# A change to a kernel

A Trainium2 kernel in raw Bass. Each change is traced through the code before it is run; then its result is given, and at the end why.

## The inputs

From the reference program:

~~~python
D_MODEL = 1024
BATCH = 1
SEQ = 1024
DEPTH = 1
ATT_HEADS = 16
ATT_HEAD_DIM = 64
KV_LATENT = 128
IDX_HEADS = 8
IDX_DIM = 64
TOPK_MAX = 256
Q_BLOCK = 128
REL_BUCKETS = 32
REL_MAX_DIST = 128
SSM_INNER = 2 * D_MODEL
SSM_HEAD_DIM = 64
SSM_HEADS = SSM_INNER // SSM_HEAD_DIM
SSM_GROUPS = 4
SSM_HEADS_PER_GROUP = SSM_HEADS // SSM_GROUPS
SSM_STATE = 128
SSM_CONV = 4
SSM_CHUNK = 128
SSM_XBC = SSM_INNER + 2 * SSM_GROUPS * SSM_STATE
FFN_DIM = 2816
FFN_CONV = 3
EPS = 1e-6
IN_SPLITS = (
    ATT_HEADS * ATT_HEAD_DIM,
    KV_LATENT,
    IDX_HEADS * IDX_DIM,
    IDX_DIM,
    IDX_HEADS,
    SSM_INNER,
    SSM_XBC,
    SSM_HEADS,
    D_MODEL,
    D_MODEL,
)
IN_COLS = sum(IN_SPLITS)
MEM_TOKENS = 256
ROPE_THETA = 10000.0
RMS_EPS = 1e-6
NEG_INF = -1e30
MLA_HEADS = 8
Q_LORA = 256
KV_LORA = 128
MLA_NOPE = 64
MLA_ROPE = 32
MLA_QK = MLA_NOPE + MLA_ROPE
MLA_V = 64
MLA_W = MLA_HEADS * MLA_V
DIFF_HEADS = 4
DIFF_D = 32
DIFF_V = 2 * DIFF_D
MEM_HEADS = 4
def setup_inputs(seed=0):
    out = dict(first_inputs(seed))
    for name, value in second_inputs(seed + 1).items():
        if name != "x":
            out[name + "_2"] = value
    return out
def setup_inputs(seed=0):
    import zlib
    import numpy as np
    out = dict(_drawn_inputs(seed))
    spreads = {}
    factors = {'kv_norm': 5.002,
     'conv_ssm_b': 6.474,
     'conv_ffn_b': 7.479,
     'norm_g_2': 8.0,
     'mla_q_norm_g_2': 8.0,
     'mla_kv_norm_g_2': 8.0,
     'mla_qn_g_2': 8.0,
     'mla_kn_g_2': 8.0,
     'diff_qn_g_2': 8.0,
     'diff_kn_g_2': 8.0,
     'diff_lambda_2': 3.97,
     'diff_subln_g_2': 8.0,
     'mem_norm_g_2': 8.0,
     'mem_qn_g_2': 8.0,
     'mem_kn_g_2': 8.0}
    for name, (base, spread) in spreads.items():
        noise = np.random.default_rng([zlib.crc32(name.encode()), seed]).standard_normal(out[name].shape)
        drawn = base * np.exp(spread * noise) if base else spread * noise
        out[name] = __import__('jax').numpy.asarray(drawn.astype(out[name].dtype))
    for name, factor in factors.items():
        out[name] = (out[name] * factor).astype(out[name].dtype)
    return out
~~~

## The kernel

This version passes the check below. Parts that the changes do not touch are left out, as marked.

~~~python
import math
from contextlib import ExitStack
import numpy as np
import concourse.bass as bass
from concourse import mybir
F32 = mybir.dt.float32
BF16 = mybir.dt.bfloat16
I32 = mybir.dt.int32
F32R = mybir.dt.float32r
ALU = mybir.AluOpType
ACT = mybir.ActivationFunctionType
AX = mybir.AxisListType
P = 128
S = 1024
D = 1024
TT = S // P
KT = D // P
EPS = 1e-6
HEADS, HD = 16, 64
LAT = 128
# ... lines 21 to 27 left out
FFN = 2816
FT = FFN // P
XT = (INNER + 2 * GROUPS * 128) // P
# ... lines 31 to 33 left out
MEMT = 256
MLAH, NOPE, ROPE, MQK = 8, 64, 32, 96
# ... lines 36 to 53 left out
def hybrid_two_blocks(nc, t):
    ctx = ExitStack()
    with ctx:
        def sb(name, shape, dt=F32):
            return ctx.enter_context(nc.sbuf_tensor(name, shape, dt))
        def sem(name):
            return ctx.enter_context(nc.semaphore(name))
# ... lines 61 to 63 left out
        def rounded(off):
            if off not in rounded_tiles:
                rounded_tiles[off] = nc.alloc_sbuf_tensor_at(f"rounded{off}", [P, Kf], F32R,
                                                             offset=arena_at + int(off * Kf) * 4)
            return rounded_tiles[off][:, :]
        def at(off, *shape):
            o, n = int(off * Kf), int(np.prod(shape))
            v = arena[:, o:o + n]
            if len(shape) == 2:
                v = v.rearrange("p (a b) -> p a b", b=shape[1])
            if len(shape) == 3:
                v = v.rearrange("p (a b c) -> p a b c", b=shape[1], c=shape[2])
            return v
# ... lines 77 to 79 left out
        after = scan[:, 1, :]
# ... lines 81 to 84 left out
        cols = sb("cols", [P, 4, P])
# ... lines 86 to 97 left out
        head_gain = sb("head_gain", [P, 2])
# ... lines 99 to 101 left out
        sub_gain, head_pair = rows[:, 352:353], rows[:, 354:356]
# ... lines 103 to 115 left out
        hT_d = dram("hT_d", [P, KT * S])
# ... lines 117 to 128 left out
        tile_of, before = {}, {}
        ALL, FOR_SCORES, FOR_TURNED, FOR_SUMS = (0, 8), (0, 4), (4, 7), (7, 8)
        def bank(name, n=1, ring=ALL):
            lo, hi = ring
            b = turn.get(ring, lo)
            b = b if b + n <= hi else lo
            turn[ring] = b + n if b + n < hi else lo
            before[name] = owner[b:b + n]
            used[b] += 1
            owner[b:b + n] = [(b, used[b])] * n
            tile_of[name] = (b, used[b], n)
            return psum_of(name)
        def psum_of(name):
            b, _, n = tile_of[name]
            return psum[:, b, :] if n == 1 else psum[:, b:b + n, :].rearrange("p a b -> p (a b)")
        def full(name):
            return filled[tile_of[name][0]]
        def completed(name):
            return filled[tile_of[name][0]], tile_of[name][1]
        def empty(name):
            return evacuated[tile_of[name][0]]
        def written(name):
            return evacuated[tile_of[name][0]], tile_of[name][1] + 1
        def vacated(name, k=0):
            b, count = before[name][k]
            return evacuated[b], count + 1
# ... lines 155 to 160 left out
        spent_by = {}
# ... lines 162 to 178 left out
        def loaded(name):
            i, count = weights[name]
            return wslot_in[i], count
        def weight_at(name, n):
            base = at(slot_at(weights[name][0]), Kf)
            return base[:, 0:(Kf // n) * n].rearrange("p (a b) -> p a b", b=n)
# ... lines 185 to 193 left out
        def w_cols(name, w, k0, kn, lo, n, gate=0, split=False):
            weight(name, [(kn, n, 0, n, w[:, k0:k0 + kn, lo:lo + n])], gate, split)
        def w_wide(name, w, kn, lo, n, gate=0, split=False):
# ... lines 197 to 221 left out
        for half in range(2):
# ... lines 223 to 238 left out
        for c, (lo, n) in enumerate(IN2):
# ... lines 240 to 257 left out
        exp_ready = sem("exp_ready")
# ... lines 259 to 264 stand in the diff
        attT_out = sem("attT_out")
# ... lines 266 to 279 left out
        rows_spent = sem("rows_spent")
# ... lines 281 to 286 stand in the diff
        nf_in = sem("nf_in")
        x3_out = sem("x3_out")
        pos_in = sem("pos_in")
        dn_spent = sem("dn_spent")
# ... lines 291 to 294 left out
        sq_ready = sem("sq_ready")
# ... lines 296 to 302 stand in the diff
        hT = at(0, KT, S)
        x_tok = at(8, TT, D)
        hs = at(16, 2, D)
        qT = at(8, KT, S)
        attT = qT
        zbuf = at(37.5, 4, 512)
        qiT, kiT = at(18, 4, S), at(22, S)
        ckvT = at(24, LAT * TT)
# ... lines 311 to 332 left out
        kshi, kslo = [[rounded(16 + 2 * n + m) for n in range(2)] for m in range(2)]
        qstack = [rounded(20 + n) for n in range(2)]
        uk_twice = [at(23.625 + 0.125 * n, P) for n in range(2)]
# ... lines 336 to 360 left out
        x1, x1E = at(0, TT, D), at(16, TT, D)
        hsE, junkE = at(24, 2, D), at(40, D)
        h2T = at(8, KT, S)
        h2hi, h2lo = [[rounded(off + k) for k in range(KT)] for off in (0, 8)]
# ... lines 365 to 372 stand in the diff
        h3hi, h3lo = [[rounded(off + k) for k in range(KT)] for off in (0, 16)]
        hs3, junkG = at(38, 2, D), at(24, D)
        pA, pB, zT = at(8, TT, 416), at(24, TT, 1024), at(32, KT, S)
        trigT = [at(13 + 0.125 * n, TT, 16) for n in range(5)]
        invf, posf, pos_i = at(13.75, 16), at(13.8125, TT), at(13.875, TT).bitcast(I32)
        lamv = at(14, 4, 32)
# ... lines 379 to 383 left out
        qtok, ktok = [[at(off, 768) for off in offs] for offs in ((46.5, 48, 8), (47.25, 11.25, 8.75))]
        krot, kr_mean = dtbuf[:, :, 1, :], stat[:, 226:234]
        htmp = at(48.75, 256)
        probs2 = [at(off, S) for off in (47, 48, 8, 9, 10, 11)] + [at(off, S) for off in range(8)]
# ... lines 388 to 394 stand in the diff
            stat_n[name] = len(stat_n) + 1
# ... lines 396 to 432 left out
        def down_step(c, k):
            return c * (FT - 1) + k + 1
# ... lines 435 to 443 left out
        def chunks(n):
            return [(lo, min(n, lo + 512)) for lo in range(0, n, 512)]
        def unit(ph, i, nk, q, k, v, **more):
            return dict(ph=ph, i=i, nk=nk, q=q, k=k, v=v, **more)
        units1 = []
# ... lines 449 to 456 left out
        N1, N_MLA = len(units1), MLAH * TT
        subs2 = []
        for h in range(MLAH):
            for i in range(TT):
                subs2.append(unit(
                    "m", i, i + 1, qTm[0:MQK, h, i * P:(i + 1) * P],
                    lambda lo, hi, h=h: kTm[0:MQK, h, lo:hi],
                    lambda b, h=h: vM[:, b, (h // 2) * P:(h // 2 + 1) * P], h=h, mask=strip[:, (7 - i) * P:S]))
        for h in range(DH // 2):
            for i in range(TT):
                for m in (2 * h, 2 * h + 1):
                    r, j = 32 * (m % 4), m // 4
                    subs2.append(unit(
                        "d", i, i + 1, pB[r:r + 32, i, j * P:(j + 1) * P],
                        lambda lo, hi, r=r, j=j: pB[r:r + 32, lo // P:hi // P, 256 + j * P:256 + (j + 1) * P],
# ... lines 472 to 484 left out
        blocks2 = [n for n, u in enumerate(subs2) if not first_map(u)]
        subs4 = [n for n, u in enumerate(subs2) if u["ph"] == "e"]
        sweeps2 = [n for n in blocks2 if subs2[n]["i"] % 4 == 3]
        T_LAG, PV_LAG = 5, 7
# ... lines 489 to 498 stand in the diff
        def held_by(s):
            return s - 6 if 6 <= s < N_MLA else s - 8 if s >= N_MLA + 8 else None
# ... lines 501 to 504 left out
        summed_at = {n + PV_LAG: n for n in sweeps2}
# ... lines 506 to 511 stand in the diff
            eng.drain()
            eng.sem_inc(phase_done, 1)
        @block.tensor
        def _(pe):
            def mm(out, lhsT, rhs, start=True, stop=True):
                return pe.matmul(out, lhsT, rhs, start=start, stop=stop)
# ... lines 518 to 520 left out
            def four(name, blocks, ring=ALL):
                out = bank(name, 1, ring)
                pe.wait_ge(*vacated(name))
# ... lines 524 to 560 stand in the diff
                pe.wait_ge(*vacated(name))
                pe.wait_ge(*vacated(name, 1))
                n = 0
                for wn in wnames:
                    wh, wl = parts_at(wn, P)
                    for k in range(8):
                        if key is not None:
                            pe.wait_ge(*parts((key, n0 + n)))
# ... lines 569 to 574 stand in the diff
                    spent_by[wn] = completed(name)
            rows_step = [0]
            def token_rows_parts(name, n, kn, xhigh, xlow, key=None):
                outs = [bank((*name, tt)) for tt in range(TT)]
                for tt in range(TT):
                    pe.wait_ge(*vacated((*name, tt)))
                for k in range(kn):
# ... lines 582 to 584 left out
                    if key is not None:
                        pe.wait_ge(*parts((key, k)))
                    for tt in range(TT):
                        here = slice(tt * P, (tt + 1) * P)
# ... lines 589 to 601 left out
            pe.wait_ge(*vacated("cols"))
            for m, r in enumerate(COL_ROWS):
                last = tr(out[:, m * P:m * P + r], row_stage[0:r, m, :])
            last.then_inc(full("cols"), 1)
            out = bank("bias")
            pe.wait_ge(*vacated("bias"))
            mm(out[0:HEADS, 0:384], relb[0:BUCKETS, :], onehot[0:BUCKETS, :]).then_inc(full("bias"), 1)
            def norm_tiles(key, src, n0, tiles, before=None):
                for tt in tiles:
# ... lines 611 to 623 stand in the diff
            for tt in range(TT):
                out = bank(("c", tt))
                pe.wait_ge(*vacated(("c", tt)))
                for k in range(KT):
                    last = mm(out[:, 0:C_N], hT[:, k, tt * P:(tt + 1) * P], wc[k], k == 0, k == KT - 1)
                last.then_inc(full(("c", tt)), 1)
            for k in (0, 4):
                spent_by[("c", k)] = completed(("c", TT - 1))
            for half in range(2):
                pe.wait_ge(*written(("ki", half)))
            for j in range(4):
                pe.wait_ge(*written(("qi", j, 1)))
            for i in range(2, TT):
                for h in range(IDXH):
                    r, nk = 64 * (h % 2), (i + 1) * P
                    out = bank(("ix", i, h), 1 if nk <= 512 else 2)
                    pe.wait_ge(*vacated(("ix", i, h)))
# ... lines 641 to 643 left out
                    last.then_inc(full(("ix", i, h)), 1)
# ... lines 645 to 647 left out
            for wn, key in (("w_uk", "ukT"), ("w_uv", "uvT")):
                pe.wait_ge(*loaded(wn))
# ... lines 650 to 657 left out
            for g in range(2):
                for j in range(KT):
# ... lines 660 to 682 stand in the diff
                        pe.wait_ge(stack_ready, u["h"] + 1)
                    out = bank(name, 1 if u["nk"] <= 4 else 2, FOR_SCORES)
                    pe.wait_ge(*vacated(name))
                    pe.wait_ge(*vacated(name, -1))
                    for lo, hi in chunks(u["nk"] * P):
                        k_high, k_low = u["k"](lo, hi)
# ... lines 689 to 694 stand in the diff
                    probs = probs1[n % len(probs1)]
                    pe.wait_ge(probs_ready, n + 1)
                    for grp in range(last_group(u) + 1):
                        four(("T", n, grp), [probs[:, b * P:(b + 1) * P] for b in range(4 * grp, min(4 * grp + 4, u["nk"]))],
                             FOR_TURNED)
                if s in summing_at1:
# ... lines 701 to 703 left out
                    if b0 == 0:
# ... lines 705 to 708 left out
                        pe.wait_ge(*vacated(name))
# ... lines 710 to 721 left out
            def ssd_front(c):
                here = slice(c * P, (c + 1) * P)
# ... lines 724 to 778 left out
            pe.wait_ge(phase_done, 4 * 4)
# ... lines 780 to 787 left out
            norm_tiles("h2", hsE, TT, range(TT))
            for tt in range(TT):
                for half in range(2):
                    pe.wait_ge(*written(("h2", tt, half)))
# ... lines 792 to 798 stand in the diff
                for tt in range(2):
                    for half in range(2):
                        pe.wait_ge(*written(("mx", tt, half)))
                for k in range(0, 8, 2):
                    pe.wait_ge(*loaded(("mem", k)))
                ws = [weight_at(("mem", k), 512) for k in range(0, 8, 2)]
                for tt in range(2):
                    out = bank(("mem", tt))
                    pe.wait_ge(*vacated(("mem", tt)))
                    for k in range(KT):
                        last = mm(out, memT[:, k, tt * P:(tt + 1) * P], ws[k // 2][:, k % 2, :], k == 0, k == KT - 1)
                    last.then_inc(full(("mem", tt)), 1)
                for k in range(0, 8, 2):
                    spent_by[("mem", k)] = completed(("mem", 1))
            for c in range(2):
# ... lines 814 to 816 left out
                for k in range(FT):
# ... lines 818 to 822 left out
                    for tt in range(TT):
                        here = slice(tt * P, (tt + 1) * P)
# ... lines 825 to 887 left out
            for s in range(STEPS2):
# ... lines 889 to 908 left out
                if s in summed_at:
# ... lines 910 to 915 left out
                    pe.wait_ge(*vacated(name))
# ... lines 917 to 920 left out
                    last.then_inc(full(name), 1)
                for j in range(2):
                    if s == pair_end[j] + 2:
                        pe.wait_ge(sub_squared, j + 1)
                        out = bank(("ss", j))
                        pe.wait_ge(*vacated(("ss", j)))
                        for tt in range(TT):
                            last = mm(out[:, 2 * tt:2 * tt + 2], odsq[:, j, tt * P:(tt + 1) * P], head_pair)
                        last.then_inc(full(("ss", j)), 1)
                    if s == pair_end[j] + 8:
                        pe.wait_ge(sub_spread, j + 1)
# ... lines 932 to 938 stand in the diff
        def _(sp):
# ... lines 940 to 951 left out
            for name, dst in ROWS:
                src = t[name]
                n = src.shape[-1]
                sp.dma_start(dst, bass.AP(src.tensor, src.offset, [[0, P], [1, n]])).then_inc(rows_in, 16)
# ... lines 956 to 999 left out
        def _(pool):
# ... lines 1001 to 1006 left out
            def split_weights(*names):
                for name in names:
                    n = 416 if name[0] == ("in2", 0) else P
                    raw = weight_at(name, n)
                    high_part, low_part = parts_at(name, n)
# ... lines 1012 to 1035 left out
            split_weights(*[("gate", g, j) for g in range(2) for j in range(KT)])
            end_phase(pool)
# ... lines 1038 to 1044 stand in the diff
                    split_weights(("x", h // 4 - 1))
            end_phase(pool)
            split_weights(*[("x", j) for j in range(3, XT)])
            end_phase(pool)
            pool.wait_ge(phase_done, 4 * 3)
# ... lines 1050 to 1123 left out
        def _(act):
            def copy(out, name, src=None, func=ACT.Copy, scale=1.0):
                act.wait_ge(*completed(name))
                src = psum_of(name) if src is None else src
                act.activation(out, src, func, scale=scale).then_inc(empty(name), 1)
            def high_part(out, src):
                return act.activation(out, src, ACT.Copy).then_inc(high_made, 1)
            def square_sum(name, src, junk, k=None):
                act.drain()
                ins = act.activation(junk, src, ACT.Square, accum_out=stat_of(name, k))
                return ins
            def scale_tile(name, key, src, buf, tt, first=False):
                if not first and tt >= 2:
                    act.wait_ge(*completed((key, tt - 2, 1)))
# ... lines 1138 to 1143 stand in the diff
                    act.wait_ge(x_in[n], 16)
# ... lines 1145 to 1161 stand in the diff
            n = 0
            for i in range(2, TT):
                for h in range(IDXH):
                    if n >= 2:
                        act.wait_ge(relu_used, n - 1)
                    nk = (i + 1) * P
# ... lines 1168 to 1205 left out
                    act.activation(dtmp[0], dtmp[2], ACT.Ln).then_inc(dt_steps, 1)
            for s in gate_out:
# ... lines 1208 to 1219 stand in the diff
                    name, h = sweep_of(u), u["h"]
                    here = slice(512 * (u["i"] // 4), 512 * (u["i"] // 4) + 512)
                    half = slice(64 * (h % 2), 64 * (h % 2) + 64)
                    copy(attT[half, h // 2, here], name, psum_of(name)[half, :])
# ... lines 1224 to 1226 left out
                if s in turned_at1:
                    n = turned_at1[s]
                    u = units1[n]
                    if u["i"] % 4 == 0 and u["h"]:
                        act.wait_ge(*completed(("PV", "a", u["h"] - 1, u["i"] // 4)))
                    for grp in range(last_group(u) + 1):
                        name = ("T", n, grp)
                        m = min(4, u["nk"] - 4 * grp)
                        step_ = PT_STEP if 4 * grp >= 4 * (u["i"] // 4) else 512
# ... lines 1236 to 1243 stand in the diff
                    p = probs1[s % len(probs1)][:, 0:u["nk"] * P]
                    act.activation(p, p, ACT.Exp, scale=-1.0, bias=negmax[:, s % 4:s % 4 + 1],
                                   accum_out=rsum[:, s % 8:s % 8 + 1]).then_inc(exp_ready, 1)
                if s in split_at1:
# ... lines 1248 to 1317 left out
            for n in range(TT + 1):
                if n < TT:
                    act.wait_ge(*written(("o", 1, n)))
                    square_sum(("h2", n), x1E[:, n, :], junkE).then_inc(squared, 1)
                    act.dma_start(x1_d[:, n * D:(n + 1) * D], x1E[:, n, :]).then_inc(x1_out, 16)
# ... lines 1323 to 1327 left out
            for k in range(KT):
                high_part(h2hi[k], h2T[:, k, :])
            for j in range(FT):
# ... lines 1331 to 1345 stand in the diff
                    act.drain()
                if k == 14:
# ... lines 1348 to 1365 stand in the diff
                if k >= 2:
                    act.wait_ge(dn_spent, down_step(1, k - 2))
                high_part(act_parts[1][k % 2][0], actT[:, k, :])
# ... lines 1369 to 1374 stand in the diff
                    act.activation(trigT[4], trigT[1], ACT.Sin, scale=0.5)
                    act.activation(lam[:, 2:4], lam[:, 0:2], ACT.Exp).then_inc(trig, 1)
            copy(kmT.rearrange("p a b -> p (a b)"), ("kmT",))
            act.wait_ge(*completed(("dn", 1, TT - 1)))
            for n in range(TT + 3):
# ... lines 1380 to 1382 left out
                if 2 <= n < TT + 2:
                    act.wait_ge(resid, n - 1)
                    act.dma_start(x3_d[:, (n - 2) * D:(n - 1) * D], x1[:, n - 2, :]).then_inc(x3_out, 16)
# ... lines 1386 to 1443 left out
            for s in range(STEPS2):
                if s in turned_at:
# ... lines 1446 to 1450 left out
                    here = slice((u["i"] % 4) * P, (u["i"] % 4 + 1) * P)
# ... lines 1452 to 1459 left out
                if s < len(subs2):
                    u, g = subs2[s], N1 + s
                    p = probs2[probs_slot(s)][:, 0:u["nk"] * P]
                    if u["ph"] == "e":
# ... lines 1464 to 1467 left out
                        for n in range(4):
                            ins = act.activation(p[:, n * MEMT:(n + 1) * MEMT], psum_of(("S", g))[:, n * MEMT:(n + 1) * MEMT],
# ... lines 1470 to 1472 left out
                        act.sem_inc(empty(("S", g)), 1)
# ... lines 1474 to 1478 left out
                for j in range(2):
# ... lines 1480 to 1490 stand in the diff
                return dve.tensor_tensor(out=out, in0=a, in1=b, op=op)
# ... lines 1492 to 1498 left out
            def with_gain(key, dst, m, col, tiles):
                for tt in tiles:
                    for half in range(2):
                        dve.wait_ge(*completed((key, tt, half)))
                        src = psum_of((key, tt, half)).rearrange("p (a b) -> p a b", b=P)
                        g = cols[:, m, col + 4 * half:col + 4 * half + 4]
                        tt_(dst[:, 4 * half:4 * half + 4, tt * P:(tt + 1) * P], src, bc(g, P), ALU.mult).then_inc(empty((key, tt, half)), 1)
            def low_part(name, out, src, high_part):
                dve.wait_ge(*high(name))
                return tt_(out, src, high_part.bitcast(F32), ALU.subtract).then_inc(parts_made, 1)
# ... lines 1509 to 1512 left out
            for m, r in enumerate(COL_ROWS):
                ins = dve.tensor_copy(cols[:, m, 0:r], src[:, m * P:m * P + r])
# ... lines 1515 to 1588 left out
            dve.drain()
# ... lines 1590 to 1603 stand in the diff
                    dve.tensor_copy(v[:, 4 * half:4 * half + 4, tt * P:(tt + 1) * P],
                                    psum_of(("v", tt, half)).rearrange("p (a b) -> p a b", b=P)).then_inc(empty(("v", tt, half)), 1)
            dve.wait_ge(bias_in, 16)
            for s in range(STEPS1):
# ... lines 1608 to 1615 left out
                if s < N1:
# ... lines 1617 to 1624 left out
                    if held >= 0:
                        dve.wait_ge(*completed(("T", held, last_group(units1[held]))))
# ... lines 1627 to 1636 stand in the diff
            for j in range(XT):
                dve.wait_ge(*completed(("xc", j)))
                a, u = xbc_at(j), psum_of(("xc", j))
                dve.tensor_scalar(a, u, cols[:, 0, 3 * XT + j:3 * XT + j + 1],
                                  cols[:, 0, CONV * XT + j:CONV * XT + j + 1], ALU.mult, ALU.add)
                for m in (2, 1, 0):
                    dve.drain()
                    ins = stt(a[:, 3 - m:S], u[:, 0:S - 3 + m], cols[:, 0, m * XT + j:m * XT + j + 1], a[:, 3 - m:S],
                              ALU.mult, ALU.add)
                ins.then_inc(empty(("xc", j)), 1)
            end_phase(dve)
            dve.wait_ge(phase_done, 4 * 3)
# ... lines 1649 to 1736 left out
            def add_to(x, key, c, tt):
                part = x[:, tt, c * 512:(c + 1) * 512]
                dve.wait_ge(*completed((key, c, tt)))
                tt_(part, part, psum_of((key, c, tt)), ALU.add).then_inc(empty((key, c, tt)), 1)
# ... lines 1741 to 1752 left out
            for k in range(KT):
                low_part(("h2", k), h2lo[k], h2T[:, k, :], h2hi[k])
# ... lines 1755 to 1764 stand in the diff
                    dve.drain()
                    if name[0] == "ug" and j >= 1:
                        gate_times_value(j - 1)
                    for m in (1, 0):
                        if m == 0:
                            dve.drain()
                        ins = stt(a[:, 2 - m:S], u[:, 0:S - 2 + m], cols[:, 2, 44 * m + ch:44 * m + ch + 1], a[:, 2 - m:S],
                                  ALU.mult, ALU.add)
                    ins.then_inc(empty(name), 1)
# ... lines 1774 to 1780 stand in the diff
                    for tt in range(2):
                        dve.wait_ge(squared, squared_n[("mem", tt)])
                        mean(("mem", tt), D)
# ... lines 1784 to 1787 left out
            for k in range(2):
                hi, lo = act_parts[1][k % 2]
# ... lines 1790 to 1803 left out
            for tt in range(2):
                ins = tt_(km[:, tt], km[:, tt], bc(r_mkn, 4, 1), ALU.mult)
# ... lines 1806 to 1975 left out
            for s in range(STEPS2):
# ... lines 1977 to 2013 left out
                if s < len(subs2):
# ... lines 2015 to 2021 left out
                    else:
                        if held is not None and not first_map(subs2[held]):
                            dve.wait_ge(*completed(("T", N1 + held, last_group(subs2[held]))))
                        dve.tensor_tensor_reduce(
                            out=probs2[probs_slot(s)][:, 0:w], in0=psum_of(name)[:, 0:w], in1=u["mask"], scale=1.0, scalar=3e38,
                            op0=ALU.add, op1=ALU.min, accum_out=negmax[:, s % 4:s % 4 + 1]).then_inc(empty(name), 1)
                for j in range(2):
                    sums = stat_of(("sub", j))
                    if s == pair_end[j] + 3:
                        dve.wait_ge(*completed(("ss", j)))
                        dve.tensor_copy(sums, psum_of(("ss", j))[:, 0:2 * TT]).then_inc(empty(("ss", j)), 1)
# ... lines 2033 to 2038 left out
                    if s == pair_end[j] + 9:
                        for half in range(2):
                            name, here = ("sr", j, half), slice(512 * half, 512 * half + 512)
                            dve.wait_ge(*completed(name))
# ... lines 2043 to 2053 stand in the diff
                    add_to(xo, "o2", c, tt)
_INS = ["x", "rel_bias", "norm_mix", "w_in", "kv_norm", "w_uk", "w_uv", "conv_ssm_w", "conv_ssm_b", "dt_bias",
        "a_log", "d_skip", "ssm_norm", "w_att_out", "w_ssm_out", "w_out", "norm_ffn", "w_ffn_up", "conv_ffn_w",
        "conv_ffn_b", "w_ffn_down", "norm_final", "mem_2", "positions_2", "norm_g_2", "w_in_2", "mla_q_norm_g_2",
# ... lines 2058 to 2071 left out
~~~

## The check

Each version is built for the chip and then run in the instruction-level simulator with its race detector on. The run must end, and the outputs must be finite and agree with the reference within bounds. A version can fail by a data race, a semaphore race, a deadlock, NaN or inf, wrong values, a read of memory that it has not written, or a refusal by the build. The simulator fills memory that was never written with NaN and refuses most reads of bytes that still belong to an earlier tile.

## Change 1, to the kernel above

~~~diff
--- before.py
+++ after.py
@@ -259,6 +259,7 @@
         probs_ready = sem("probs_ready")
         sub_squared = sem("sub_squared")
         sub_spread = sem("sub_spread")
+        sub_gated = sem("sub_gated")
         phase_done = sem("phase_done")
         z_out = [sem(f"z_out{i}") for i in range(4)]
         hT_out = sem("hT_out")
@@ -281,6 +282,8 @@
         resid = sem("resid")
         x1_out = sem("x1_out")
         silu_made = sem("silu_made")
+        act_made = sem("act_made")
+        low_rows_spent = sem("low_rows_spent")
         high_made = sem("high_made")
         parts_made = sem("parts_made")
         mem_in = sem("mem_in")
@@ -296,7 +299,8 @@
         sq_made = sem("sq_made")
         keys_scaled = sem("keys_scaled")
         maximum4 = sem("maximum4")
-        stack_high = sem("stack_high")
+        key_high = [sem(f"key_high{m}") for m in range(2)]
+        query_high = sem("query_high")
         stack_ready = sem("stack_ready")
         uk_doubled = sem("uk_doubled")
         out_done = sem("out_done")
@@ -365,8 +369,8 @@
         accF = [at(38 + n, S) for n in range(2)]
         actT = at(16, FT, S)
         act_parts = [[[rounded(off + n) for n in range(2)] for off in offs]
-                     for offs in ((12, 14), (8, 38))]
-        memx, memT, memkv, kmT = (at(8, 2, D), at(10, KT, MEMT), at(40, 2, 512),
+                     for offs in ((8, 10), (8, 38))]
+        memx, memT, memkv, kmT = (at(12, 2, D), at(14, KT, MEMT), at(40, 2, 512),
                                    scan[:, :, :].rearrange("p (a c) b -> p a (c b)", a=2))
         nfb = at(12, D)
         h3T = at(16, KT, S)
@@ -388,7 +392,7 @@
         pT2 = [at(41, 4, 512), at(43, 8, 512)]
         odT, odsq, rs_wide = at(16, 2, S), at(18, 2, S), at(20, 2, TT, P)
         xo = at(24, TT, D)
-        y2hi, y2lo = [[rounded(off + k) for k in range(KT)] for off in (0, 32)]
+        y2hi, y2lo = [[rounded(off) for off in offs] for offs in ((8, 9, 10, 11, 22, 23, 0, 1), range(32, 32 + KT))]
         stat_col, stat_n, stat_at = {}, {}, {}
         squared_n = {}
         def chain(name, col, width, by_act=False):
@@ -489,10 +493,12 @@
         sweeps1 = [n for n, u in enumerate(units1) if u["i"] % 4 == 3]
         T_LAG1, PV_LAG1 = 4, 5
         turned_at1 = {n + T_LAG1: n for n in range(N1)}
-        summing_at1 = {n + PV_LAG1 + m: (n, 2 * m) for n in sweeps1 for m in range(units1[n]["nk"] // 2)}
+        summing_at1 = {n + PV_LAG1 + (units1[n]["nk"] == 4) + m: (n, 2 * m) for n in sweeps1
+                       for m in range(units1[n]["nk"] // 2)}
         summed_at1 = {s: n for s, (n, b) in summing_at1.items() if b == units1[n]["nk"] - 2}
         STEPS1 = max(summed_at1) + 2
-        stacked_at1 = {TT * h + 2: h + 1 for h in range(HEADS - 1)}
+        keys_at1 = {TT * h + 2 * m: (h + 1, m) for h in range(HEADS - 1) for m in range(2)}
+        queries_at1 = {TT * h + 2: h + 1 for h in range(HEADS - 1)}
         split_at1 = {16 * j + 15 + PV_LAG1 + 13: j for j in range(KT - 1)}
         def probs_slot(n):
             return n % 6 if n < N_MLA else 6 + (n - N_MLA) % 8
@@ -506,6 +512,8 @@
         STEPS2 = len(subs2) + PV_LAG + 2
         pair_end = {j: max(n for n in sweeps2 if subs2[n]["ph"] == "d" and subs2[n]["h"] == 2 * j + 1) + PV_LAG + 1
                     for j in range(2)}
+        y2_at = {N_MLA + 12 + 3 * k: k for k in range(4)}
+        y2_at[pair_end[0] + 11] = 4
         def last_group(u):
             return (u["nk"] - 1) // 4
         def end_phase(eng):
@@ -524,37 +532,21 @@
                 for n, src in enumerate(blocks):
                     last = tr(out[:, n * P:(n + 1) * P], src)
                 last.then_inc(full(name), 1)
-            def stationary_weights(name, wnames, xT, both=False):
-                for wn in wnames:
-                    pe.wait_ge(*loaded(wn))
-                if both:
-                    out2 = bank(name, 2)
-                    pe.wait_ge(*vacated(name))
-                    pe.wait_ge(*vacated(name, 1))
-                for half in range(2):
-                    if both:
-                        out = out2[:, half * 512:half * 512 + 512]
-                    else:
-                        out = bank((*name, half))
-                        pe.wait_ge(*vacated((*name, half)))
-                    n = 0
-                    for wn in wnames:
-                        w = weight_at(wn, P)
-                        for k in range(8):
-                            last = mm(out, w[:, k, :], xT[:, n, half * 512:half * 512 + 512],
-                                      n == 0, n == 8 * len(wnames) - 1)
-                            n += 1
-                    if not both:
-                        last.then_inc(full((*name, half)), 1)
-                if both:
-                    last.then_inc(full(name), 1)
-                for wn in wnames:
-                    spent_by[wn] = completed(name if both else (*name, 1))
+            def stationary_weights(name, wname, xT, half):
+                pe.wait_ge(*loaded(wname))
+                out = bank((*name, half))
+                pe.wait_ge(*vacated((*name, half)))
+                w = weight_at(wname, P)
+                for k in range(KT):
+                    last = mm(out, w[:, k, :], xT[:, k, half * 512:half * 512 + 512], k == 0, k == KT - 1)
+                last.then_inc(full((*name, half)), 1)
+                if half:
+                    spent_by[wname] = completed((*name, 1))
             def three(out, whigh, wlow, xhigh, xlow, first, last):
                 mm(out, whigh, xlow, first, False)
                 mm(out, whigh, xhigh, False, False)
                 return mm(out, wlow, xhigh, False, last)
-            def stationary_parts(name, wnames, xhigh, xlow, key=None, n0=0):
+            def stationary_parts(name, wnames, xhigh, xlow, key=None, n0=0, half_way=None):
                 for wn in wnames:
                     pe.wait_ge(*split(wn))
                 out2 = bank(name, 2)
@@ -569,6 +561,8 @@
                         for lo in (0, 512):
                             last = three(out2[:, lo:lo + 512], wh[:, k, :], wl[:, k, :], xhigh[n0 + n][:, lo:lo + 512],
                                          xlow[n0 + n][:, lo:lo + 512], n == 0, n == 8 * len(wnames) - 1)
+                        if half_way is not None and n == 3:
+                            last.then_inc(half_way, 1)
                         n += 1
                 last.then_inc(full(name), 1)
                 for wn in wnames:
@@ -611,13 +605,14 @@
                     pe.wait_ge(scaled, n0 + tt + 1)
                     for half in range(2):
                         four((key, tt, half), [src[:, tt % 2, (4 * half + n) * P:(4 * half + n + 1) * P] for n in range(4)])
-            norm_tiles("hx", hs, 0, range(TT))
-            for tt in range(TT):
-                for half in range(2):
-                    pe.wait_ge(*written(("hx", tt, half)))
-            stationary_weights(("ki",), ["ki"], hT)
-            for j in range(4):
-                stationary_weights(("qi", j), [("qi", j)], hT)
+            for half in range(2):
+                norm_tiles("hx", hs, 0, range(4 * half, 4 * half + 4))
+                for tt in range(4 * half, 4 * half + 4):
+                    for part in range(2):
+                        pe.wait_ge(*written(("hx", tt, part)))
+                stationary_weights(("ki",), "ki", hT, half)
+                for j in range(4):
+                    stationary_weights(("qi", j), ("qi", j), hT, half)
             for k in (0, 4):
                 pe.wait_ge(*loaded(("c", k)))
             wc = [weight_at(("c", k - k % 4), C_N)[:, k % 4, :] for k in range(KT)]
@@ -660,23 +655,20 @@
                     stationary_parts(("gate", g, j), [("gate", g, j)], hAhi, hAlo)
             end_phase(pe)
             pe.wait_ge(phase_done, 4 * 1)
-            def keys_twice(h):
-                out = bank(("kk", h), 2, FOR_SCORES)
-                pe.wait_ge(*vacated(("kk", h)))
-                pe.wait_ge(*vacated(("kk", h), 1))
+            def keys_twice(h, half):
+                name = ("kk", h, half)
+                out = bank(name, 1, FOR_SCORES)
+                pe.wait_ge(*vacated(name))
                 pe.wait_ge(uk_doubled, h + 1)
-                for lo, hi in chunks(S):
-                    last = mm(out[:, lo:hi], uk_twice[h % 2], ckvT[:, lo:hi])
-                last.then_inc(full(("kk", h)), 1)
-            keys_twice(0)
+                mm(out, uk_twice[h % 2], ckvT[:, half * 512:half * 512 + 512]).then_inc(full(name), 1)
+            for half in range(2):
+                keys_twice(0, half)
             for tt in range(TT):
                 for half in range(2):
                     out = bank(("v", tt, half))
                     pe.wait_ge(*vacated(("v", tt, half)))
                     mm(out, ckvT[:, tt * P:(tt + 1) * P], uvT[:, half * 512:half * 512 + 512]).then_inc(full(("v", tt, half)), 1)
             for s in range(STEPS1):
-                if s in stacked_at1:
-                    keys_twice(stacked_at1[s])
                 if s < N1:
                     u, name = units1[s], ("S", s)
                     if u["i"] == 0:
@@ -689,6 +681,8 @@
                         mm(out[:, lo:hi], u["q"], k_high, True, False)
                         last = mm(out[:, lo:hi], u["q"], k_low, False, True)
                     last.then_inc(full(name), 1)
+                if s in keys_at1:
+                    keys_twice(*keys_at1[s])
                 if s in turned_at1:
                     n = turned_at1[s]
                     u = units1[n]
@@ -792,7 +786,7 @@
             end_phase(pe)
             for j in range(FT):
                 stationary_parts(("ug", j), [("up", j, 0)], h2hi, h2lo, "h2" if j == 0 else None)
-                stationary_parts(("uv", j), [("up", j, 1)], h2hi, h2lo)
+                stationary_parts(("uv", j), [("up", j, 1)], h2hi, h2lo, half_way=low_rows_spent if j == FT - 1 else None)
             end_phase(pe)
             def memory():
                 norm_tiles("mx", hs3, 2 * TT, range(2))
@@ -932,7 +926,6 @@
                         for half in range(2):
                             four(("sr", j, half), [rs_wide[:, j, 4 * half + n, :] for n in range(4)])
             end_phase(pe)
-            pe.wait_ge(phase_done, 4 * 10)
             for c in range(2):
                 token_rows_parts(("o2", c), 512, 8, y2hi, y2lo, "y2" if c == 0 else None)
         @block.sync
@@ -1038,7 +1031,7 @@
             pool.wait_ge(phase_done, 4 * 1)
             for h in range(HEADS):
                 if h >= 2:
-                    pool.wait_ge(*completed(("kk", h - 2)))
+                    pool.wait_ge(*completed(("kk", h - 2, 1)))
                 pool.tensor_copy(uk_twice[h % 2].rearrange("p (a b) -> p a b", b=HD),
                                  ukT[:, h * HD:(h + 1) * HD].unsqueeze(1).broadcast_to([P, 2, HD])).then_inc(uk_doubled, 1)
                 if h in (6, 10, 14):
@@ -1138,6 +1131,11 @@
                 act.wait_ge(*rooted(name))
                 r = stat_of(name)
                 act.activation(buf[:, tt % 2, :], src, ACT.Copy, scale=r).then_inc(scaled, 1)
+            def index_inputs(half):
+                here = slice(half * 512, half * 512 + 512)
+                copy(kiT[:, here], ("ki", half))
+                for j in range(4):
+                    copy(qiT[:, j, here], ("qi", j, half))
             junkA = at(18, D)
             for n in range(TT + 2):
                 if n < TT:
@@ -1145,17 +1143,14 @@
                     square_sum(("x", n), x_tok[:, n, :], junkA).then_inc(squared, 1)
                 if n >= 2:
                     scale_tile(("x", n - 2), "hx", x_tok[:, n - 2, :], hs, n - 2)
-            act.wait_ge(*written("cols"))
+                if n == TT - 1:
+                    act.drain()
+                    index_inputs(0)
             for tt in range(TT):
-                for half in range(2):
-                    act.wait_ge(*written(("hx", tt, half)))
+                for part in range(2):
+                    act.wait_ge(*written(("hx", tt, part)))
             act.dma_start(hT_d, hT.rearrange("p k s -> p (k s)")).then_inc(hT_out, 16)
-            act.drain()
-            for half in range(2):
-                copy(kiT[:, half * 512:half * 512 + 512], ("ki", half))
-            for j in range(4):
-                for half in range(2):
-                    copy(qiT[:, j, half * 512:half * 512 + 512], ("qi", j, half))
+            index_inputs(1)
             for tt in range(TT):
                 copy(craw[:, tt, :], ("c", tt), psum_of(("c", tt))[:, 0:168])
             act.wait_ge(mean_ready, stat_n["ckv"])
@@ -1208,12 +1203,16 @@
                 act.wait_ge(s, 16 * KT)
             end_phase(act)
             act.wait_ge(phase_done, 4 * 1)
-            def stack_highs(h):
+            def key_highs(h, half):
+                act.wait_ge(*completed(("kk", h, half)))
+                act.activation(kshi[h % 2][:, half * 512:half * 512 + 512], psum_of(("kk", h, half)),
+                               ACT.Copy).then_inc(key_high[half], 1)
+            def query_highs(h):
                 r, j = 64 * (h % 2), h // 2
-                act.wait_ge(*completed(("kk", h)))
-                act.activation(kshi[h % 2], psum_of(("kk", h)), ACT.Copy)
-                act.activation(qstack[h % 2][r:r + 64, :], qT[r:r + 64, j, :], ACT.Copy).then_inc(stack_high, 1)
-            stack_highs(0)
+                act.activation(qstack[h % 2][r:r + 64, :], qT[r:r + 64, j, :], ACT.Copy).then_inc(query_high, 1)
+            for half in range(2):
+                key_highs(0, half)
+            query_highs(0)
             for s in range(STEPS1):
                 if s - 1 in summed_at1:
                     u = units1[summed_at1[s - 1]]
@@ -1236,8 +1235,10 @@
                         off = pT1_columns(u, 4 * grp) + (u["i"] % 4) * P / Kf
                         copy(at(off, 4, step_)[:, 0:m, 0:P], name,
                              psum_of(name)[:, 0:m * P].rearrange("p (a b) -> p a b", b=P))
-                if s in stacked_at1:
-                    stack_highs(stacked_at1[s])
+                if s - 1 in keys_at1:
+                    key_highs(*keys_at1[s - 1])
+                if s in queries_at1:
+                    query_highs(queries_at1[s])
                 if s < N1:
                     u = units1[s]
                     act.wait_ge(*written(("S", s)))
@@ -1331,15 +1332,20 @@
                 act.wait_ge(*written(("ug", j)))
                 g = actT[:, j, :]
                 act.activation(g, g, ACT.Silu).then_inc(silu_made, 1)
-            end_phase(act)
-            act.wait_ge(phase_done, 4 * 7)
+            act.wait_ge(low_rows_spent, 1)
+            act.wait_ge(act_made, 2)
+            for k in range(2):
+                high_part(act_parts[0][k][0], actT[:, k, :])
+            act.wait_ge(*completed(("uv", FT - 1)))
             act.dma_start(memx, t["mem_2"][0].rearrange("(a p) n -> p a n", p=P)).then_inc(mem_in, 16)
             act.dma_start(x1.rearrange("p a n -> p (a n)"), x1_d).then_inc(back_in[2], 16)
-            for k in range(FT):
-                if k >= 2:
-                    act.wait_ge(dn_spent, down_step(0, k - 2))
+            end_phase(act)
+            for k in range(2, FT):
+                act.wait_ge(dn_spent, down_step(0, k - 2))
+                act.wait_ge(act_made, k + 1)
                 high_part(act_parts[0][k % 2][0], actT[:, k, :])
                 if k == 3:
+                    act.wait_ge(act_made, FT)
                     act.wait_ge(mem_in, 16)
                     for tt in range(2):
                         square_sum(("mem", tt), memx[:, tt, :], hs3[:, tt, :]).then_inc(squared, 1)
@@ -1348,18 +1354,6 @@
                     for tt in range(2):
                         scale_tile(("mem", tt), "mx", memx[:, tt, :], hs3, tt)
             act.wait_ge(*completed(("dn", 0, TT - 1)))
-            nf = t["norm_final"]
-            act.dma_start(nfb, bass.AP(nf.tensor, nf.offset, [[0, P], [1, D]])).then_inc(nf_in, 16)
-            lv = t["diff_lambda_2"]
-            act.dma_start(lamv, bass.AP(lv.tensor, lv.offset, [[0, P], [32, 4], [1, 32]])).then_inc(pos_in, 16)
-            for n, name in enumerate(("mla_qn_g_2", "mla_kn_g_2")):
-                act.dma_start(head_gain[0:NOPE, n:n + 1], t[name][0, 0:NOPE].rearrange("(p o) -> p o", o=1),
-                              allow_slow_non_contiguous=True).then_inc(pos_in, 16)
-            for half in range(2):
-                act.dma_start(sub_gain[64 * half:64 * half + 64, :], t["diff_subln_g_2"][0].rearrange("(p o) -> p o", o=1),
-                              allow_slow_non_contiguous=True).then_inc(pos_in, 16)
-            act.dma_start(pos_i, t["positions_2"][0].rearrange("(a p) -> p a", p=P),
-                          allow_slow_non_contiguous=True).then_inc(pos_in, 16)
             act.wait_ge(*completed(("mx", 1, 1)))
             act.drain()
             for k in range(FT):
@@ -1369,6 +1363,18 @@
                 if k == 1:
                     for tt in range(2):
                         copy(memkv[:, tt, :], ("mem", tt))
+                    nf = t["norm_final"]
+                    act.dma_start(nfb, bass.AP(nf.tensor, nf.offset, [[0, P], [1, D]])).then_inc(nf_in, 16)
+                    lv = t["diff_lambda_2"]
+                    act.dma_start(lamv, bass.AP(lv.tensor, lv.offset, [[0, P], [32, 4], [1, 32]])).then_inc(pos_in, 16)
+                    for n, name in enumerate(("mla_qn_g_2", "mla_kn_g_2")):
+                        act.dma_start(head_gain[0:NOPE, n:n + 1], t[name][0, 0:NOPE].rearrange("(p o) -> p o", o=1),
+                                      allow_slow_non_contiguous=True).then_inc(pos_in, 16)
+                    for half in range(2):
+                        act.dma_start(sub_gain[64 * half:64 * half + 64, :], t["diff_subln_g_2"][0].rearrange("(p o) -> p o", o=1),
+                                      allow_slow_non_contiguous=True).then_inc(pos_in, 16)
+                    act.dma_start(pos_i, t["positions_2"][0].rearrange("(a p) -> p a", p=P),
+                                  allow_slow_non_contiguous=True).then_inc(pos_in, 16)
                 if k == 12:
                     act.wait_ge(angle, 1)
                     act.activation(trigT[3], trigT[1], ACT.Sin)
@@ -1480,11 +1486,21 @@
                     if s == pair_end[j] + 1:
                         act.wait_ge(*written(("PV", "d", 2 * j + 1, 1)))
                         act.activation(odsq[:, j, :], odT[:, j, :], ACT.Square).then_inc(sub_squared, 1)
+                if s in y2_at:
+                    k = y2_at[s]
+                    if k < 4:
+                        act.wait_ge(*written(("PV", "m", MLAH - 1, 1)))
+                    else:
+                        act.wait_ge(sub_gated, 1)
+                    high_part(y2hi[k], zT[:, k, :])
+            act.wait_ge(sub_gated, 2)
+            high_part(y2hi[5], zT[:, 5, :])
+            for k in (6, 7):
+                act.wait_ge(*written(("PV", "e", 2 * (k - 6) + 1, 1)))
+                high_part(y2hi[k], zT[:, k, :])
             end_phase(act)
             act.wait_ge(phase_done, 4 * 10)
             act.dma_start(xo.rearrange("p a n -> p (a n)"), x3_d).then_inc(back_in[3], 16)
-            for k in range(KT):
-                high_part(y2hi[k], zT[:, k, :])
         @block.vector
         def _(dve):
             def tt_(out, a, b, op):
@@ -1590,14 +1606,20 @@
             stt(adt, dt, -1.0, bc(r_alog, TT, 1), ALU.mult, ALU.mult)
             end_phase(dve)
             dve.wait_ge(phase_done, 4 * 1)
-            def stack_lows(h):
+            def key_lows(h, half):
+                here = slice(half * 512, half * 512 + 512)
+                dve.wait_ge(key_high[half], h + 1)
+                tt_(kslo[h % 2][:, here], psum_of(("kk", h, half)), kshi[h % 2][:, here].bitcast(F32),
+                    ALU.subtract).then_inc(empty(("kk", h, half)), 1)
+            def query_lows(h):
                 r, j = 64 * (h % 2), h // 2
                 other = 64 - r
                 q_high = qstack[h % 2][r:r + 64, :].bitcast(F32)
-                dve.wait_ge(stack_high, h + 1)
-                tt_(kslo[h % 2], psum_of(("kk", h)), kshi[h % 2].bitcast(F32), ALU.subtract).then_inc(empty(("kk", h)), 1)
+                dve.wait_ge(query_high, h + 1)
                 tt_(qstack[h % 2][other:other + 64, :], qT[r:r + 64, j, :], q_high, ALU.subtract).then_inc(stack_ready, 1)
-            stack_lows(0)
+            for half in range(2):
+                key_lows(0, half)
+            query_lows(0)
             for tt in range(TT):
                 for half in range(2):
                     dve.wait_ge(*completed(("v", tt, half)))
@@ -1627,10 +1649,12 @@
                     dve.tensor_tensor_reduce(
                         out=probs1[s % len(probs1)][:, 0:w], in0=out[:, 0:w], in1=u["mask"], scale=1.0, scalar=3e38,
                         op0=ALU.add, op1=ALU.min, accum_out=negmax[:, s % 4:s % 4 + 1]).then_inc(empty(name), 1)
-                if s in stacked_at1:
-                    stack_lows(stacked_at1[s])
-                if s in split_at1:
-                    k = split_at1[s]
+                if s - 2 in keys_at1:
+                    key_lows(*keys_at1[s - 2])
+                if s - 3 in queries_at1:
+                    query_lows(queries_at1[s - 3])
+                if s - 2 in split_at1:
+                    k = split_at1[s - 2]
                     low_part(("hB", k), hBlo[k], hT[:, k, :], hBhi[k])
             low_part(("hB", KT - 1), hBlo[KT - 1], hT[:, KT - 1, :], hBhi[KT - 1])
             end_phase(dve)
@@ -1755,10 +1779,14 @@
             dve.wait_ge(phase_done, 4 * 6)
             def gate_times_value(j):
                 dve.wait_ge(silu_made, j + 1)
-                tt_(actT[:, j, :], actT[:, j, :], accF[j % 2], ALU.mult)
+                tt_(actT[:, j, :], actT[:, j, :], accF[j % 2], ALU.mult).then_inc(act_made, 1)
             for j in range(FT):
                 pair = [(actT[:, j, :], ("ug", j), j), (accF[j % 2], ("uv", j), FT + j)]
                 for a, name, ch in pair:
+                    if name == ("uv", FT - 1):
+                        for k in range(2):
+                            hi, lo = act_parts[0][k]
+                            low_part(("act", 0, k), lo, actT[:, k, :], hi)
                     dve.wait_ge(*completed(name))
                     u = psum_of(name)
                     dve.tensor_scalar(a, u, cols[:, 3, ch:ch + 1], cols[:, 1, 44 + ch:45 + ch], ALU.mult, ALU.add)
@@ -1774,7 +1802,7 @@
             dve.drain()
             gate_times_value(FT - 1)
             end_phase(dve)
-            for k in range(FT):
+            for k in range(2, FT):
                 hi, lo = act_parts[0][k % 2]
                 low_part(("act", 0, k), lo, actT[:, k, :], hi)
                 if k == 5:
@@ -2043,11 +2071,14 @@
                             stt(odT[:, j, here], psum_of(name), sub_gain, odT[:, j, here],
                                 ALU.mult, ALU.mult).then_inc(empty(name), 1)
                             dve.drain()
-                            tt_(zT[:, 4 + j, here], zT[:, 4 + j, here], odT[:, j, here], ALU.mult)
+                            ins = tt_(zT[:, 4 + j, here], zT[:, 4 + j, here], odT[:, j, here], ALU.mult)
+                        ins.then_inc(sub_gated, 1)
+                if s - 1 in y2_at:
+                    k = y2_at[s - 1]
+                    low_part(("y2", k), y2lo[k], zT[:, k, :], y2hi[k])
+            for k in (5, 6, 7):
+                low_part(("y2", k), y2lo[k], zT[:, k, :], y2hi[k])
             end_phase(dve)
-            dve.wait_ge(phase_done, 4 * 10)
-            for k in range(KT):
-                low_part(("y2", k), y2lo[k], zT[:, k, :], y2hi[k])
             dve.wait_ge(back_in[3], 16)
             for c in range(2):
                 for tt in range(TT):
~~~

### Trace

1. Hunks in order.
   - Semaphores `sub_gated`, `act_made`, `low_rows_spent`, `key_high[2]`, `query_high`.
   - `act_parts[0]` moves from 12..15 to 8..11, `memx` to 12..13, `memT` to 14..15. `y2hi` moves to 8,9,10,11,22,23,0,1.
   - `summing_at1` shifts one step for nk 4. `keys_at1`, `queries_at1` and `y2_at` are new.
   - PE: `stationary_weights` works per half, `stationary_parts` gains `half_way`, index matmuls are interleaved with the `hx` tiles, `keys_twice` uses one bank per half, and the wait on 4*10 goes.
   - Pool: waits on `("kk", h - 2, 1)`.
   - ACT: `index_inputs`, `key_highs`, `query_highs`; the waits on `cols` and 4*7 go; activation splits start early; small loads are delayed; `y2` highs 0..4 move into the loop.
   - DVE: matching lows, `act_made` and `sub_gated` increments, and the wait on 4*10 goes.

2. Index inputs. At n=7 ACT squares x7, scales tile 5, drains, then waits for `("ki", 0)`. Can this cycle? PE needs tiles 0..3 only, and `scaled` already covers tile 5. Tiles 6 and 7 are scaled after `index_inputs(0)`, and PE reaches them only in its second half. All squares precede the stop. The eight `hx` fours of half 0 fill the ring of eight; `ki` and `qi` take banks that `with_gain` releases. In half 1 the `hx` fours may take `qi` banks, which `index_inputs(0)` releases without needing tile 6. No cycle in printed lines.

3. `qiT` at 18..21 overlays `junkA` at 18. The last junk write is at n=7, before `act.drain()`; n=8 and 9 square nothing. Does the removed wait on `cols` expose `row_stage`? `copy` waits for `("ki", 0)`, and PE issued the `cols` transposes and the bias matmul earlier. The Trainium skill's TensorE page says matmuls complete in program order, so those reads are over.

4. All five index weights must now be resident until half 1, since `spent_by` is set only `if half:`. With fewer than five slots the load of `("qi", 3)` could wait for ever on `ki`. The slot count is in left-out lines; the printed memory block holds at least four weights at once. This stays an unknown, not a finding.

5. Score ring, banks 0..3. Initial `kk` halves take 0 and 1. Then S0 takes 2, kk(1,0) 3, S1 0, S2 1, kk(1,1) 2, S3 3, S4 0-1, S5 2-3, S6 0-1, S7 2-3; head 1 begins at 0.
   - S3 needs kk(1,0) released. ACT makes its high at step 1, DVE its low at step 2, after S2. Neither needs S3.
   - S5 needs kk(1,1): high at ACT step 3, low at DVE step 4, after S4. S4 needs only S1 and S2.
   - Head 1: S8 0, kk(2,0) 1, S9 2, S10 3, kk(2,1) 0, S11 1 (DVE step 10), S12 2-3, S13 0-1 (DVE step 12). All earlier.
   - Last transfer is head 15: keys at 112 and 114, query at 114, lows at 114, 116, 117; S120 waits `stack_ready` 16. Reached in time.

6. Stack buffers. Writing `kshi[(h+1) % 2]` at ACT step 8h+1 waits for kk(h+1,0), which PE issues after S(8h), hence after head h-1's last read. `query_highs` at 8h+2 follows on the same queue, and the DVE lows wait on `key_high` or `query_high`. Both key lows precede the query low carrying `stack_ready`. Each `key_high[half]` counts h+1 in order, so no increment can stand in for another half's. ACT reads the `kk` bank first and DVE only after its increment, so there is no bank collision.

7. `summing_at1`: for head h, nk 4 gives 8h+9 and 8h+10; nk 8 gives 8h+12..8h+15; the next head begins at 8h+17. No key collides. ACT evacuates at 8h+11 and 8h+16, before bank 7 is needed again. Delayed `split_at1` ends at 129+2=131, inside STEPS1 = 137. The last, k=7, keeps its tail line.

8. Early activation splits. Locations 8..11 are `h2lo[0..3]`, read by PE. `half_way` fires on the second half of n=3 in uv 21, so every later matmul reads rows 4..7 at 12..15. ACT writes 8 and 10 after `low_rows_spent` 1; DVE writes 9 and 11 after the highs. Can DVE block PE? DVE holds these lows before consuming uv 21, but PE needs only older banks released. ACT needs Silu 21, whose ug DVE already processed. It proceeds.

9. `act_made` follows each product, so high k waits k+1. At k=3 the wait for FT covers `accF` at 38..39 before `hs3` overwrites it. `memx` at 12..13 and x1 at 0..7 are loaded after `completed(("uv", FT - 1))`, the last reads of `h2lo` and `h2hi`. High and low counts keep the order act 0,1,2..21.

10. Without 4*7 on ACT, can its eighth increment replace another engine's seventh? ACT first passes `dn_spent` steps, which need DVE lows issued after DVE's end of phase 7 and PE matmuls after PE's. Pool's side is left out; down weights that it splits would tie it too. With 4*10, PE and DVE show no later end of phase, so the count of 40 is still exact for ACT.

11. Small loads. `nfb` 12 and `pos_i` 13.875 overlay `memx`; `lamv` 14 overlays `memT`. They are now issued at k=1 after both `copy(memkv...)`, each of which waits for the memory matmuls. Those matmuls finish after the normalization reads of `memx`. That closes the overlay; `angle` at k=12 comes later.

12. `y2`. MLA probabilities use 47,48,8..11; others use 0..7. Highs 0..3 at steps 76,79,82,85 wait for the last `m` sum, after all `m` transposes. High 4 goes to 22: `rs_wide` ends at 22, so it and `odT` do not overlap; other tenants of 22..23 are in left-out lines. With 64 `d` entries, as the pairing of maps suggests, `pair_end[0]` is 103 and step 114 is distinct from those four; DVE gates at 112.
   - Highs 6 and 7 at 0 and 1 come after ACT's loop, which has consumed every transpose, so no probability read remains.
   - `y2lo[k]` replaces `zT[k]` in place, elementwise. For 4 and 5, `sub_gated` covers the last multiplication of both halves; for 6 and 7, the memory sums are waited on. Order 0..7 matches on both engines.

13. PE starts `o2` early but waits on `parts` for each k. `xo` at 24 loads only after all engines pass phase 10, so `pB` is no longer read, and DVE waits for `back_in[3]`. No stale addition.

14. The printed lines show no fault. The riskiest new access is the write of activation parts over `h2lo[0..3]` during uv 21; `act.wait_ge(low_rows_spent, 1)` closes it. The main doubt is the weight slot count, then the tenants of 22..23. The forecast is a pass.

Verdict before the run: it passes the check (chance of passing: 75 in 100).

### Result

The version passed the check. It also gave the right result on a Trainium2 chip.

## Why change 1 passed

A near version deadlocked:

~~~text
DeadlockException: Deadlock detected!
simulate(): machine quiescent with 21 timeline(s) still parked — deadlock:
  core 0 I-15611: parked on SemWait { wait: SyncWait { sync_type: semaphore, id: 107, ant_name: Some("filled7"), wait_mode: sem_ge_imm, wait_value: Some(3), wait_reg: None }, receive_overhead_ns: 0 }
  core 0 I-16123: parked on SemWait { wait: SyncWait { sync_type: semaphore, id: 141, ant_name: Some("mean_ready"), wait_mode: sem_ge_imm, wait_value: Some(9), wait_reg: None }, receive_overhead_ns: 35 }
[cut]
~~~

From that version to this one:

~~~diff
--- before.py
+++ after.py
@@ -1132,4 +1132,9 @@
                 r = stat_of(name)
                 act.activation(buf[:, tt % 2, :], src, ACT.Copy, scale=r).then_inc(scaled, 1)
+            def index_inputs(half):
+                here = slice(half * 512, half * 512 + 512)
+                copy(kiT[:, here], ("ki", half))
+                for j in range(4):
+                    copy(qiT[:, j, here], ("qi", j, half))
             junkA = at(18, D)
             for n in range(TT + 2):
@@ -1139,16 +1144,12 @@
                 if n >= 2:
                     scale_tile(("x", n - 2), "hx", x_tok[:, n - 2, :], hs, n - 2)
-            act.wait_ge(*written("cols"))
-            act.drain()
-            for half in range(2):
-                here = slice(half * 512, half * 512 + 512)
-                copy(kiT[:, here], ("ki", half))
-                for j in range(4):
-                    copy(qiT[:, j, here], ("qi", j, half))
-                if half == 0:
-                    for tt in range(TT):
-                        for part in range(2):
-                            act.wait_ge(*written(("hx", tt, part)))
-                    act.dma_start(hT_d, hT.rearrange("p k s -> p (k s)")).then_inc(hT_out, 16)
+                if n == TT - 1:
+                    act.drain()
+                    index_inputs(0)
+            for tt in range(TT):
+                for part in range(2):
+                    act.wait_ge(*written(("hx", tt, part)))
+            act.dma_start(hT_d, hT.rearrange("p k s -> p (k s)")).then_inc(hT_out, 16)
+            index_inputs(1)
             for tt in range(TT):
                 copy(craw[:, tt, :], ("c", tt), psum_of(("c", tt))[:, 0:168])
~~~

The easiest place to break was the order in which ACT scales tiles and empties index banks. Counting banks from the first `hx` four, tiles 0 to 3 take places 1 to 8, `("ki", 0)` place 9, `("qi", 0..3, 0)` places 10 to 13, and `("hx", 5, 1)` place 17. In a ring of eight, places 1, 9 and 17 are one bank, so PE cannot write `("hx", 5, 1)` before ACT copies `("ki", 0)`.

ACT's scaling of tile 7 waits for `completed((key, tt - 2, 1))`, which is `("hx", 5, 1)`. The near version ran the whole scaling loop before any index copy, so each engine waited for the other. The message does not name the engine behind its wait for `filled7` at 3, and the bank number of place 1 depends on left-out lines, so that wait cannot be tied to ACT. If only `cols` and `bias` took banks 0 and 1 before, place 17 is on bank 2, and `filled7` at 3 is place 22, `("ki", 1)`, the completion that `spent_by` records for the `ki` weight; such a wait would be downstream. The `mean_ready` wait is likely downstream.

Here `if n == TT - 1:` calls `index_inputs(0)` after tile 5 and before tiles 6 and 7. It needs only tiles 0 to 3, already scaled, so the bank is emptied first. The rule comes from the code's ring and waits; the message confirms the stall.

The trace in hindsight. The forecast was right. Step 2 decided it: half 0 needs only tiles 0 to 3, and ACT empties the index banks "without needing tile 6". Step 2 named only the `qi` banks; the first half-1 four that waits for an index copy is `("hx", 5, 1)`, on the bank of `("ki", 0)`. Step 14 ranked another access as riskiest.

Steps 4, 10 and 12 rested partly on left-out lines: the weight slot count, Pool's part in the phases, the tenants of 22 and 23, and the number of `d` entries. The pass settles for the simulator that all five index weights fit and that these orders hold; the chip run gave the right result.

To carry over. When matmul groups on a shared bank ring are interleaved with transposes fed by the engine that empties those groups, count the ring to the first reused bank. Check that the emptying copy is issued before that engine waits for the transpose reusing the bank.
